# Cross-partition square sums for the q and k norms recast as split float32r matmuls, with the remainder formed on GpSimd

A Trainium2 kernel in raw Bass, reviewed for correctness before it was run.

## The reference

~~~python
import math
import jax, jax.numpy as jnp
from jax import lax
import numpy as np
D_MODEL = 1024
BATCH = 1
SEQ = 1024
DEPTH = 1
CTX_LEN = 256
GRID_W = 64
CHUNK = 64
NORM_EPS = 1e-6
GDN_HEADS = 4
GDN_DK = 128
GDN_DV = 128
GDN_QKV = 3 * GDN_HEADS * GDN_DK
GLA_HEADS = 4
GLA_DK = 64
GLA_DV = 128
GLA_RANK = 16
GLA_NORMALIZER = 16.0
D_FF = 2816
SPLITS = (GDN_HEADS * GDN_DK, GDN_HEADS * GDN_DK, GDN_HEADS * GDN_DV, GDN_HEADS * GDN_DV,
          2 * GDN_HEADS, 2 * GDN_HEADS,
          GLA_HEADS * GLA_DK, GLA_HEADS * GLA_DK, GLA_HEADS * GLA_DV, GLA_HEADS * GLA_DV, 2 * GLA_RANK)
D_IN_PROJ = sum(SPLITS)
MIX_WIDTH = GDN_HEADS * GDN_DV + GLA_HEADS * GLA_DV
kernel_name = "hybrid_gdn_gla_prefix_dit"
def _rms_norm(x, gain):
    xf = x.astype(jnp.float32)
    y = xf * lax.rsqrt(jnp.mean(xf * xf, axis=-1, keepdims=True) + NORM_EPS)
    return (y * gain).astype(x.dtype)
def _modulate(h, shift, scale):
    return h * (1.0 + scale) + shift
def _heads(t, n_heads):
    b, l, cdim = t.shape
    return t.reshape(b, l, n_heads, cdim // n_heads).transpose(0, 2, 1, 3)
def _merge_heads(t):
    b, h, l, d = t.shape
    return t.transpose(0, 2, 1, 3).reshape(b, l, h * d)
def _l2norm(t):
    return t * lax.rsqrt(jnp.sum(t * t, axis=-1, keepdims=True) + 1e-6)
def _flip(t):
    return jnp.flip(t, axis=2)
def _conv1d_centred(x, w):
    l = x.shape[1]
    xp = jnp.pad(x, ((0, 0), (1, 1), (0, 0)))
    return xp[:, :l] * w[0] + xp[:, 1:l + 1] * w[1] + xp[:, 2:] * w[2]
def _conv_grid_3x3(x, w, b):
    bsz, l, cdim = x.shape
    rows = l // GRID_W
    img = x.reshape(bsz, rows, GRID_W, cdim)
    out = lax.conv_general_dilated(img, w[:, :, None, :], window_strides=(1, 1), padding="SAME",
                                   dimension_numbers=("NHWC", "HWIO", "NHWC"), feature_group_count=cdim)
    return out.reshape(bsz, l, cdim) + b
def _to_chunks(t):
    b, h, l = t.shape[:3]
    t = t.reshape(b, h, l // CHUNK, CHUNK, *t.shape[3:])
    return jnp.moveaxis(t, 2, 0)
def _from_chunks(t):
    t = jnp.moveaxis(t, 0, 2)
    b, h, n, cs, d = t.shape
    return t.reshape(b, h, n * cs, d)
def _gdn_scan(q, k, v, g, beta, s0):
    q, k, v, g, beta = map(_to_chunks, (q, k, v, g, beta))
    dv = v.shape[-1]
    gc = jnp.cumsum(g, axis=-1)
    incl = jnp.tril(jnp.ones((CHUNK, CHUNK), dtype=bool))
    strict = jnp.tril(jnp.ones((CHUNK, CHUNK), dtype=bool), -1)
    diff = gc[..., :, None] - gc[..., None, :]
    decay = jnp.where(incl, jnp.exp(jnp.where(incl, diff, 0.0)), 0.0)
    kb = k * beta[..., None]
    lower = jnp.where(strict, jnp.einsum("nbhcd,nbhsd->nbhcs", kb, k) * decay, 0.0)
    rhs = jnp.concatenate([v * beta[..., None], kb * jnp.exp(gc)[..., None]], axis=-1)
    sol = lax.linalg.triangular_solve(jnp.eye(CHUNK, dtype=lower.dtype) + lower, rhs,
                                      left_side=True, lower=True, unit_diagonal=True)
    u, w = sol[..., :dv], sol[..., dv:]
    attn = jnp.einsum("nbhcd,nbhsd->nbhcs", q, k) * decay
    def step(S, xs):
        q_c, k_c, u_c, w_c, a_c, g_c = xs
        v_new = u_c - jnp.einsum("bhcd,bhde->bhce", w_c, S)
        o = (jnp.einsum("bhcd,bhde->bhce", q_c * jnp.exp(g_c)[..., None], S)
             + jnp.einsum("bhcs,bhse->bhce", a_c, v_new))
        g_last = g_c[..., -1:]
        S = S * jnp.exp(g_last)[..., None] + jnp.einsum(
            "bhcd,bhce->bhde", k_c * jnp.exp(g_last - g_c)[..., None], v_new)
        return S, o
    s_final, o = lax.scan(step, s0, (q, k, u, w, attn, gc))
    return _from_chunks(o), s_final
def _gla_scan(q, k, v, gk, s0):
    q, k, v, gk = map(_to_chunks, (q, k, v, gk))
    gc = jnp.cumsum(gk, axis=-2)
    incl = jnp.tril(jnp.ones((CHUNK, CHUNK), dtype=bool))[:, :, None]
    def step(S, xs):
        q_c, k_c, v_c, g_c = xs
        o_inter = jnp.einsum("bhcd,bhde->bhce", q_c * jnp.exp(g_c), S)
        diff = g_c[..., :, None, :] - g_c[..., None, :, :]
        dec = jnp.where(incl, jnp.exp(jnp.where(incl, diff, 0.0)), 0.0)
        attn = jnp.einsum("bhcd,bhsd,bhcsd->bhcs", q_c, k_c, dec)
        o = o_inter + jnp.einsum("bhcs,bhse->bhce", attn, v_c)
        g_last = g_c[..., -1:, :]
        S = S * jnp.exp(g_last)[..., 0, :, None] + jnp.einsum(
            "bhcd,bhce->bhde", k_c * jnp.exp(g_last - g_c), v_c)
        return S, o
    s_final, o = lax.scan(step, s0, (q, k, v, gc))
    return _from_chunks(o), s_final
def _bidirectional(scan_fn, lat_f, lat_b, ctx_f, ctx_b, s0):
    o_cf, s_cf = scan_fn(*ctx_f, s0)
    o_cb, s_cb = scan_fn(*[_flip(t) for t in ctx_b], s0)
    o_lf, _ = scan_fn(*lat_f, s_cf)
    o_lb, _ = scan_fn(*[_flip(t) for t in lat_b], s_cb)
    return o_lf + _flip(o_lb), o_cf + _flip(o_cb)
def _gdn_prepare(q, k, v, a, b, conv_w, a_log, dt_bias):
    qkv = jax.nn.silu(_conv1d_centred(jnp.concatenate([q, k, v], axis=-1), conv_w))
    q, k, v = jnp.split(qkv, 3, axis=-1)
    q = _l2norm(_heads(q, GDN_HEADS)) * (GDN_DK ** -0.5)
    k = _l2norm(_heads(k, GDN_HEADS))
    v = _heads(v, GDN_HEADS)
    bsz, l = a.shape[:2]
    a = a.reshape(bsz, l, 2, GDN_HEADS)
    g = -jnp.exp(a_log) * jax.nn.softplus(a + dt_bias)
    beta = jax.nn.sigmoid(b.reshape(bsz, l, 2, GDN_HEADS))
    return q, k, v, g.transpose(2, 0, 3, 1), beta.transpose(2, 0, 3, 1)
def _gla_prepare(q, k, v, lr, w_gk, b_gk):
    q = _heads(q, GLA_HEADS) * (GLA_DK ** -0.5)
    k = _heads(k, GLA_HEADS)
    v = _heads(v, GLA_HEADS)
    bsz, l = lr.shape[:2]
    lr = lr.reshape(bsz, l, 2, GLA_RANK)
    gk = jax.nn.log_sigmoid(jnp.einsum("blzr,zrc->zblc", lr, w_gk) + b_gk[:, None, None, :]) / GLA_NORMALIZER
    return q, k, v, _heads(gk[0], GLA_HEADS), _heads(gk[1], GLA_HEADS)
def _hybrid_mixer(h_lat, h_ctx, w_in, gdn_conv, gdn_a_log, gdn_dt_bias, gdn_norm,
                  gla_w_gk, gla_b_gk, gla_norm, w_out, with_ctx_out):
    idx = np.cumsum(SPLITS)[:-1].tolist()
    p_lat = jnp.split((h_lat @ w_in).astype(jnp.float32), idx, axis=-1)
    p_ctx = jnp.split((h_ctx @ w_in).astype(jnp.float32), idx, axis=-1)
    bsz = h_lat.shape[0]
    ql, kl, vl, gl, bl = _gdn_prepare(p_lat[0], p_lat[1], p_lat[2], p_lat[4], p_lat[5], gdn_conv, gdn_a_log, gdn_dt_bias)
    qc, kc, vc, gcx, bc = _gdn_prepare(p_ctx[0], p_ctx[1], p_ctx[2], p_ctx[4], p_ctx[5], gdn_conv, gdn_a_log, gdn_dt_bias)
    s0_a = jnp.zeros((bsz, GDN_HEADS, GDN_DK, GDN_DV), jnp.float32)
    o_a_lat, o_a_ctx = _bidirectional(
        _gdn_scan,
        (ql, kl, vl, gl[0], bl[0]), (ql, kl, vl, gl[1], bl[1]),
        (qc, kc, vc, gcx[0], bc[0]), (qc, kc, vc, gcx[1], bc[1]), s0_a)
    lq, lk, lv, lgf, lgb = _gla_prepare(p_lat[6], p_lat[7], p_lat[8], p_lat[10], gla_w_gk, gla_b_gk)
    cq, ck, cv, cgf, cgb = _gla_prepare(p_ctx[6], p_ctx[7], p_ctx[8], p_ctx[10], gla_w_gk, gla_b_gk)
    s0_b = jnp.zeros((bsz, GLA_HEADS, GLA_DK, GLA_DV), jnp.float32)
    o_b_lat, o_b_ctx = _bidirectional(
        _gla_scan,
        (lq, lk, lv, lgf), (lq, lk, lv, lgb),
        (cq, ck, cv, cgf), (cq, ck, cv, cgb), s0_b)
    def merge(o_a, z, o_b, gate, dtype):
        y_a = _merge_heads(_rms_norm(o_a, gdn_norm)) * jax.nn.silu(z)
        y_b = _merge_heads(_rms_norm(o_b, gla_norm)) * jax.nn.silu(gate)
        return (jnp.concatenate([y_a, y_b], axis=-1).astype(w_out.dtype) @ w_out).astype(dtype)
    y_lat = merge(o_a_lat, p_lat[3], o_b_lat, p_lat[9], h_lat.dtype)
    y_ctx = merge(o_a_ctx, p_ctx[3], o_b_ctx, p_ctx[9], h_ctx.dtype) if with_ctx_out else None
    return y_lat, y_ctx
def _conv_ffn(h, w_up, conv_w, conv_b, w_down, on_grid):
    u = h @ w_up
    u = _conv_grid_3x3(u, conv_w, conv_b) if on_grid else _conv1d_centred(u, conv_w[1]) + conv_b
    a, v = jnp.split(u, 2, axis=-1)
    return (jax.nn.silu(a) * v) @ w_down
def setup_inputs(seed: int = 0) -> dict:
    key = jax.random.key(seed)
    ks = jax.random.split(key, 24)
    n = jax.random.normal
    d = D_MODEL
    dt = jnp.exp(jax.random.uniform(ks[9], (DEPTH, 2, GDN_HEADS), minval=math.log(1e-3), maxval=math.log(0.1)))
    return {
        "x": n(ks[0], (BATCH, SEQ, d), jnp.float32),
        "c": n(ks[1], (BATCH, d), jnp.float32),
        "ctx": n(ks[2], (BATCH, CTX_LEN, d), jnp.float32),
        "c_ctx": n(ks[3], (d,), jnp.float32),
        "w_mod": n(ks[4], (DEPTH, d, 6 * d), jnp.float32) * d ** -0.5,
        "b_mod": n(ks[5], (DEPTH, 6 * d), jnp.float32) * 0.01,
        "norm1": 1.0 + 0.02 * n(ks[6], (DEPTH, d), jnp.float32),
        "w_in": n(ks[7], (DEPTH, d, D_IN_PROJ), jnp.float32) * d ** -0.5,
        "gdn_conv": n(ks[8], (DEPTH, 3, GDN_QKV), jnp.float32) * 3 ** -0.5,
        "gdn_a_log": jnp.log(jax.random.uniform(ks[10], (DEPTH, 2, GDN_HEADS), minval=1.0, maxval=16.0)),
        "gdn_dt_bias": dt + jnp.log(-jnp.expm1(-dt)),
        "gdn_norm": 1.0 + 0.02 * n(ks[11], (DEPTH, GDN_DV), jnp.float32),
        "gla_w_gk": n(ks[12], (DEPTH, 2, GLA_RANK, GLA_HEADS * GLA_DK), jnp.float32) * GLA_RANK ** -0.5,
        "gla_b_gk": 0.1 * n(ks[13], (DEPTH, 2, GLA_HEADS * GLA_DK), jnp.float32),
        "gla_norm": 1.0 + 0.02 * n(ks[14], (DEPTH, GLA_DV), jnp.float32),
        "w_out": n(ks[15], (DEPTH, MIX_WIDTH, d), jnp.float32) * MIX_WIDTH ** -0.5,
        "norm2": 1.0 + 0.02 * n(ks[16], (DEPTH, d), jnp.float32),
        "w_up": n(ks[17], (DEPTH, d, 2 * D_FF), jnp.float32) * d ** -0.5,
        "ffn_conv": n(ks[18], (DEPTH, 3, 3, 2 * D_FF), jnp.float32) / 3.0,
        "ffn_conv_b": 0.01 * n(ks[19], (DEPTH, 2 * D_FF), jnp.float32),
        "w_down": n(ks[20], (DEPTH, D_FF, d), jnp.float32) * D_FF ** -0.5,
        "final_norm": 1.0 + 0.02 * n(ks[21], (d,), jnp.float32),
    }
def reference(x, c, ctx, c_ctx, w_mod, b_mod, norm1, w_in, gdn_conv, gdn_a_log, gdn_dt_bias, gdn_norm,
              gla_w_gk, gla_b_gk, gla_norm, w_out, norm2, w_up, ffn_conv, ffn_conv_b, w_down, final_norm):
    sc_lat = jax.nn.silu(c)[:, None, :]
    sc_ctx = jax.nn.silu(c_ctx)
    for i in range(DEPTH):
        last = i == DEPTH - 1
        m_lat = jnp.split(sc_lat @ w_mod[i] + b_mod[i], 6, axis=-1)
        m_ctx = jnp.split(sc_ctx @ w_mod[i] + b_mod[i], 6, axis=-1)
        h_lat = _modulate(_rms_norm(x, norm1[i]), m_lat[0], m_lat[1])
        h_ctx = _modulate(_rms_norm(ctx, norm1[i]), m_ctx[0], m_ctx[1])
        y_lat, y_ctx = _hybrid_mixer(h_lat, h_ctx, w_in[i], gdn_conv[i], gdn_a_log[i], gdn_dt_bias[i], gdn_norm[i],
                                     gla_w_gk[i], gla_b_gk[i], gla_norm[i], w_out[i], not last)
        x = x + m_lat[2] * y_lat
        h_lat = _modulate(_rms_norm(x, norm2[i]), m_lat[3], m_lat[4])
        x = x + m_lat[5] * _conv_ffn(h_lat, w_up[i], ffn_conv[i], ffn_conv_b[i], w_down[i], True)
        if not last:
            ctx = ctx + m_ctx[2] * y_ctx
            h_ctx = _modulate(_rms_norm(ctx, norm2[i]), m_ctx[3], m_ctx[4])
            ctx = ctx + m_ctx[5] * _conv_ffn(h_ctx, w_up[i], ffn_conv[i], ffn_conv_b[i], w_down[i], False)
    return _rms_norm(x, final_norm)
_drawn_inputs = setup_inputs
def setup_inputs(seed=0):
    import zlib
    import numpy as np
    out = dict(_drawn_inputs(seed))
    spreads = {}
    factors = {'b_mod': 3.04,
     'norm1': 3.637,
     'gdn_norm': 22.363,
     'gla_b_gk': 2.762,
     'gla_norm': 25.128,
     'norm2': 14.099,
     'ffn_conv_b': 31.667,
     'final_norm': 7.215}
    for name, (base, spread) in spreads.items():
        noise = np.random.default_rng([zlib.crc32(name.encode()), seed]).standard_normal(out[name].shape)
        drawn = base * np.exp(spread * noise) if base else spread * noise
        out[name] = __import__('jax').numpy.asarray(drawn.astype(out[name].dtype))
    for name, factor in factors.items():
        out[name] = (out[name] * factor).astype(out[name].dtype)
    return out
~~~

## The kernel before

This version passed the check below.

Parts that the change does not touch are left out, as marked.

~~~python
from contextlib import ExitStack
import concourse.bass as bass
from concourse import mybir
F32 = mybir.dt.float32
F32R = mybir.dt.float32r
U8 = mybir.dt.uint8
BF16 = mybir.dt.bfloat16
ACT = mybir.ActivationFunctionType
ALU = mybir.AluOpType
AX_X = mybir.AxisListType.X
P = 128
D = 1024
KT = D // P
LAT = 1024
CTX = 256
TOK = LAT + CTX
NL = LAT // P
NC = CTX // P
NT = NL + NC
H = 4
HW = H * P
GRID = 64
ROWS = LAT // GRID
FF = 2816
FT = FF // P
EPS = 1e-6
LEVELS = 7
CV = 1 + LAT + 1 + CTX + 1
CO = CV - 2
CTX_AT = LAT + 1
ORDER = (8, 9, 0, 7, 1, 6, 2, 5, 3, 4)
SLOT = [ORDER.index(c) for c in range(NT)]
BATCHES = ((0, 4), (4, 4), (8, 2))
BLK = 32
BPITCH = BLK * P + BLK
SLABS = 2 * NT
# ... lines 37 to 42 left out
RANK = 16
BMOD, NORM1, NORM2, CONV, NGDN, NGLA, BGK, CLAT, CCTX, NPV = 0, 48, 56, 64, 100, 101, 102, 106, 114, 122
CTILES = 3 * H
NFC = 10 * 2 * FT // 4
# ... lines 47 to 62 left out
def program(nc, x, c, ctx, c_ctx, w_mod, b_mod, norm1, w_in, gdn_conv, gdn_a_log, gdn_dt_bias, gdn_norm,
            gla_w_gk, gla_b_gk, gla_norm, w_out, norm2, w_up, ffn_conv, ffn_conv_b, w_down, final_norm, out,
            stop=99):
    BASE = 16512
# ... lines 67 to 69 left out
    with es:
        sems = []
        def sem(name):
            sems.append(nc.alloc_semaphore(name))
# ... lines 74 to 78 left out
        PS = es.enter_context(nc.psum_tensor("PS", [P, 8, 512], F32))
# ... lines 80 to 88 left out
        ident = place("ident", [P, P], 0)
        ones = place("ones", [P, P], 0.5)
        tri = place("tri", [P, 2, P], 1)
        suf = place("suf", [P, 2, P], 2)
# ... lines 93 to 126 left out
        s_cst = sem("constants")
        s_pool = sem("pool_step")
        s_vt = sem("vectors_turned")
        s_vc = sem("vector_columns")
        s_sc = sem("silu_c")
        s_wm = [[sem(f"w_mod_in{i}{kh}") for kh in range(2)] for i in range(4)]
        s_mod = sem("modulation_ready")
        s_mp, s_mr, s_mt = sem("modulation_product"), sem("modulation_row"), sem("modulation_turned")
        mrow = place("mrow", [2, 4, 512], 190)
        s_gain = sem("gains_ready")
        s_xin = [sem(f"x_in{q}") for q in range(3)]
        s_qd = sem("masks_made")
        s_xs = sem("x_squares")
        s_xr = sem("x_rms")
        s_xi = sem("x_rstd")
        s_xn = sem("x_normed")
        s_xt = sem("x_turned")
        s_hta = sem("h_by_act")
        s_htv = sem("h_by_dve")
        s_wz = sem("wgk_zeroed")
        wmv = w_mod[0].rearrange("(k p) n -> p k n", p=P)
        x_tok, ctx_tok = x[0], ctx[0]
        wq = [place(f"wq{i}", [P, KT, P], 55 + 4 * i) for i in range(3)]
        raw = [place(f"raw{i}", [P, CV], 67 + 5.0625 * i) for i in range(3)]
        qT = place("qT", [P, H, LAT], 86)
        kT = place("kT", [P, H, CO], 102)
        vtok = place("vtok", [P, NT, HW], 122.25)
        cv = [place(f"cv{i}", [P, CO], 143 + 5.0625 * i) for i in range(3)]
        csq = place("csq", [P, CO], 159)
        crn = place("crn", [P, CO], 164.5)
        lrab = place("lrab", [48, TOK], 186)
        ztile = place("ztile", [P, 1032], 186)
        wm2 = [place(f"wm2{i}", [P, KT // 2, 512], 170 + 8 * i) for i in range(2)]
        macc = place("macc", [P, 8, 512], 191.84375)
        s_m2 = [sem(f"w_mod_rest_in{i}") for i in range(2)]
        s_ma, s_msp = sem("modulation_sum"), sem("modulation_sum_spilled")
        m_dram = nc.dram_tensor("modulation_spill", (P, 8, 512), F32, kind="Internal").ap()
        hT_dram = nc.dram_tensor("h_spill", (P, KT, LAT), F32, kind="Internal").ap()
        w_img = nc.dram_tensor("gdn_w_image", (SLABS * 16 * BPITCH,), F32, kind="Internal").ap()
        x_img = nc.dram_tensor("gdn_x_image", (SLABS * 16 * BPITCH,), F32, kind="Internal").ap()
        xt_img = nc.dram_tensor("gdn_xt_image", (SLABS * 16 * BPITCH,), F32, kind="Internal").ap()
        s_zt, s_zi, s_hs = sem("zero_tile"), sem("images_zeroed"), sem("h_spilled")
        wlr = place("wlr", [P, KT, 48], 83)
        wg0 = place("wg0", [P, KT, P], 142.25)
        s_wg0 = sem("first_gla_value_weights_in")
        s_lw = sem("w_lrab_in")
        s_lm_, s_le = sem("lrab_product"), sem("lrab_ready")
        s_pad = sem("pads_zero")
        s_win = [sem(f"w_qkv_in{i}") for i in range(3)]
        s_mm = [sem(f"qkv_products{i}") for i in range(3)]
        s_bank = [sem(f"qkv_banks_free{i}") for i in range(3)]
        s_raw = [sem(f"qkv_raw{i}") for i in range(3)]
        s_cs = [sem(f"conv_step{i}") for i in range(3)]
        s_sil = [sem(f"qkv_silu{i}") for i in range(3)]
        s_csq = [sem(f"qk_squares{i}") for i in range(2)]
        s_css = [sem(f"qk_square_sums{i}") for i in range(2)]
        s_qu = sem("q_unit_norm_used")
        s_cri = [sem(f"qk_inverse_norms{i}") for i in range(2)]
        s_vtt = sem("v_turned")
        win = w_in[0].rearrange("(k p) n -> p k n", p=P)
        BANK = (0, 2, 5)
        PARTS = (((0, 512), (512, 512)),) + (((0, 512), (512, 512), (1024, 256)),) * 2
# ... lines 189 to 191 left out
        with nc.Block() as block:
            @block.sync
            def _(sp):
# ... lines 195 to 236 left out
                for h in range(1, H):
                    load(h)
                    if h == 1:
                        sp.wait_ge(s_hta, 2 + NT)
                        sp.wait_ge(s_htv, 2 + NT)
                        sp.dma_start(hT_dram, hT[:, :, 0:LAT]).then_inc(s_hs, 16)
                    for i in range(4 * h - 1, min(4 * h + 3, 16)):
                        rest(i)
# ... lines 245 to 256 left out
            def _(g):
                g.memset(ident[:, :], 0.0).then_inc(s_pool, 1)
                g.memset(ones[:, :], 1.0).then_inc(s_pool, 1)
                g.memset(mtmp[:, :, :], 0.0).then_inc(s_pool, 1)
                g.memset(epsc[:, :], EPS).then_inc(s_pool, 1)
# ... lines 262 to 265 left out
                g.affine_select(out=ident[:, :], in_=ident[:, :], compare_op=ALU.not_equal, fill=1.0, base=0,
                                pattern=[[-1, P]], channel_multiplier=1).then_inc(s_cst, 1)
                for dst, base, step in ((tri[:, 0, :], 0, 1), (tri[:, 1, :], 0, -1), (suf[:, 0, :], -1, -1), (suf[:, 1, :], -1, 1)):
                    g.affine_select(out=dst, in_=ones[:, :], compare_op=ALU.is_ge, fill=0.0, base=base,
                                    pattern=[[step, P]], channel_multiplier=-step).then_inc(s_cst, 1)
                n = 4
                for lvl in range(LEVELS):
                    m = 1 << lvl
                    for side in range(2):
                        v = mtmp[:, side * LEVELS + lvl, :].rearrange("p (b h x) -> p b h x", h=2, x=m)[:, :, side, :]
                        lo = m if side == 0 else 0
                        src = ones[:, 0:64].rearrange("p (b x) -> p b x", x=m)
                        g.affine_select(out=v, in_=src, compare_op=ALU.is_ge, fill=0.0, base=-lo,
                                        pattern=[[-2 * m, 64 // m], [0, m]], channel_multiplier=1).then_inc(s_pool, 1)
                        n += 1
                        g.wait_ge(s_pool, n)
                        g.affine_select(out=v, in_=v, compare_op=ALU.is_ge, fill=0.0, base=lo + m - 1,
                                        pattern=[[2 * m, 64 // m], [0, m]], channel_multiplier=-1).then_inc(s_cst, 1)
                g.wait_ge(s_wz, 1)
                g.dma_start(wgk[0:RANK, 0, :], gla_w_gk[0, 0]).then_inc(s_wgk, 16)
                g.dma_start(wgk[RANK:2 * RANK, 1, :], gla_w_gk[0, 1]).then_inc(s_wgk, 16)
                for j in range(4):
                    lo, hi = j * NFC, min((j + 1) * NFC, 18 * FT)
                    g.dma_start(frow[0:hi - lo, j, :], fr[lo:hi, :]).then_inc(s_fv, 16)
                g.dma_start(frow[NFC - 2 * FT:NFC, 3, :], fb).then_inc(s_fv, 16)
                g.dma_start(hbias[:, 0, :], gdn_dt_bias.rearrange("o a b -> o (a b)").to_broadcast([P, 8])).then_inc(s_hb, 16)
                g.dma_start(hbias[:, 1, :], gdn_a_log.rearrange("o a b -> o (a b)").to_broadcast([P, 8])).then_inc(s_hb, 16)
                g.wait_ge(s_mp, 4)
                g.wait_ge(s_xn, NT)
                g.memset(ztile[:, :], 0.0).then_inc(s_zt, 1)
            @block.tensor
            def _(pe):
                pe.wait_ge(s_cst, 1)
                pe.wait_ge(s_vec, 9 * 16)
                pe.transpose(PS[:, 1, 0:NPV], vrow[0:NPV, :], ident[0:NPV, 0:NPV]).then_inc(s_vt, 1)
                pe.wait_ge(s_sc, 2)
                def turn_mods(v):
                    pe.wait_ge(s_mr, v + 1)
                    for j in range(4):
                        tr = pe.transpose(PS[:, 6, 2 * (4 * v + j):2 * (4 * v + j) + 2], mrow[0:2, v, j * P:(j + 1) * P], ident[0:2, 0:2])
                    tr.then_inc(s_mt, 1)
                for v in range(4):
                    if v == 2:
                        pe.wait_ge(s_fv, 5 * 16)
                        for j in range(4):
                            tr = pe.transpose(PS[:, 1, P + 0:P + NFC] if j == 0 else PS[:, 2, (j - 1) * P:(j - 1) * P + NFC],
                                              frow[0:NFC, j, :], ident[0:NFC, 0:NFC])
                        tr.then_inc(s_vt, 1)
                    if v >= 2:
                        pe.wait_ge(s_mr, v - 1)
                    for k in range(KT):
                        if k % 4 == 0:
                            pe.wait_ge(s_wm[v][k // 4], 16)
                        mm = pe.matmul(PS[0:2, 3 * (v % 2), :], scol[:, k, :], wm[v][:, k, :], start=(k == 0), stop=(k == KT - 1))
                    mm.then_inc(s_mp, 1)
                    if v:
                        turn_mods(v - 1)
                turn_mods(3)
                def turn(t):
                    u = t % 2
                    pe.wait_ge(s_xn, t + 1)
                    pe.wait_ge(s_hta, t + 1)
                    pe.wait_ge(s_htv, t + 1)
                    for k in range(KT):
                        tr = pe.transpose(PS[:, 4 + 2 * u + k // 4, (k % 4) * P:(k % 4 + 1) * P],
                                          xt[:, t, k * P:(k + 1) * P], ident[:, :])
                    tr.then_inc(s_xt, 1)
                def product(kind, h):
                    pe.wait_ge(s_win[kind], h * 16 + 16)
                    pe.wait_ge(s_bank[kind], h + 1)
                    for b, (t0, n) in enumerate(PARTS[kind]):
                        for k in range(KT):
                            mm = pe.matmul(PS[:, BANK[kind] + b, 0:n], wq[kind][:, k, :], hT[:, k, t0:t0 + n],
                                           start=(k == 0), stop=(k == KT - 1))
                    mm.then_inc(s_mm[kind], 1)
                def sums(kind, h):
                    pe.wait_ge(s_csq[kind], h + 1)
                    for b, (t0, n) in enumerate(PARTS[kind]):
                        c0 = t0 + (t0 == LAT)
                        mm = pe.matmul(PS[:, BANK[kind] + b, 0:n], ones[:, :], csq[:, c0:c0 + n], start=True, stop=True)
                    mm.then_inc(s_css[kind], 1)
                def turn_v(h):
                    pe.wait_ge(s_sil[2], h + 1)
                    for ch in range(NT):
                        c0 = ch * P + (ch >= NL)
                        tr = pe.transpose(PS[:, 5 + ch // 4, (ch % 4) * P:(ch % 4 + 1) * P], cv[2][:, c0:c0 + P], ident[:, :])
                    tr.then_inc(s_vtt, 1)
                def head(h, last_v):
                    product(0, h)
                    if last_v is not None:
                        turn_v(last_v)
                    product(1, h)
                    sums(0, h)
                    product(2, h)
                    sums(1, h)
                turn(0)
                pe.wait_ge(s_mod, 1)
                for t in range(1, 4):
                    turn(t)
                pe.wait_ge(s_hta, 6)
                pe.wait_ge(s_htv, 6)
                def first(kind, b, turns):
                    t0, n = PARTS[kind][b]
                    pe.wait_ge(s_win[kind], 16)
                    for k in range(KT):
                        if k % 2 == 1 and k // 2 < len(turns):
                            turn(turns[k // 2])
                        mm = pe.matmul(PS[:, BANK[kind] + b, 0:n], wq[kind][:, k, :], hT[:, k, t0:t0 + n], start=(k == 0), stop=(k == KT - 1))
                    return mm
                first(0, 0, ())
# ... lines 376 to 400 left out
            def _(a):
# ... lines 402 to 416 left out
                        ev = a.activation(hT[:, k, t * P:(t + 1) * P], PS[:, 4 + 2 * u, k * P:(k + 1) * P], ACT.Identity,
                                          scale=gain[:, row * KT + k:row * KT + k + 1], bias=mods[:, k, row:row + 1])
                    ev.then_inc(s_hta, 1)
                for q, (t0, t1) in enumerate(((0, 4), (4, NL), (NL, NT))):
                    a.wait_ge(s_xin[q], 16)
                    for t in range(t0, t1):
                        squares(t)
                    root0(t0, t1)
                    if q == 0:
                        a.wait_ge(s_gain, 1)
                    for t in range(t0, t1):
                        h_tile(t)
                a.sem_inc(s_bank[0], 1)
                a.sem_inc(s_bank[1], 1)
                def evac(kind, h):
                    a.wait_ge(s_mm[kind], h + 1)
                    if kind == 2:
                        a.wait_ge(s_pad, 1)
                    b = BANK[kind]
                    ev = a.activation(raw[kind][:, 1:1 + LAT], PS[:, b:b + 2, :].rearrange("p a n -> p (a n)"), ACT.Copy)
                    if kind:
                        ev = a.activation(raw[kind][:, 2 + LAT:2 + LAT + CTX], PS[:, b + 2, 0:CTX], ACT.Copy)
                    ev.then_inc(s_raw[kind], 1)
                def silu(kind, h):
                    n = CO if kind else LAT
                    a.wait_ge(s_cs[kind], h * 3 + 3)
                    a.activation(cv[kind][:, 0:n], cv[kind][:, 0:n], ACT.Silu).then_inc(s_sil[kind], 1)
                    if kind < 2:
                        a.wait_ge(s_sil[kind], h + 1)
                        a.activation(csq[:, 0:n], cv[kind][:, 0:n], ACT.Square).then_inc(s_csq[kind], 1)
                def root(kind, h):
                    a.wait_ge(s_css[kind], h + 1)
                    if kind:
                        a.wait_ge(s_qu, h + 1)
                    b = BANK[kind]
                    ev = a.activation(crn[:, 0:LAT], PS[:, b:b + 2, :].rearrange("p a n -> p (a n)"), ACT.Sqrt, bias=epsc[:, :])
                    if kind:
                        ev = a.activation(crn[:, CTX_AT:CO], PS[:, b + 2, 0:CTX], ACT.Sqrt, bias=epsc[:, :])
                        ev.then_inc(s_bank[kind], 1)
                    else:
                        ev.then_inc(s_bank[kind], 1)
                def head(h, u):
                    evac(0, h)
                    silu(0, h)
                    evac(1, h)
                    root(0, h)
                    silu(1, h)
                    evac(2, h)
                    root(1, h)
                    silu(2, h)
                for h in range(H):
                    head(h, 0)
                a.wait_ge(s_zi, 320)
                for b, (t0, w) in enumerate(PARTS[1]):
                    a.wait_ge(s_lm_, b + 1)
                    a.activation(lrab[:, t0:t0 + w], PS[0:48, b, 0:w], ACT.Copy).then_inc(s_le, 1)
            @block.vector
            def _(v):
                v.sem_inc(s_htv, 2)
                v.wait_ge(s_vt, 1)
                v.tensor_copy(vcol[:, 0:NPV], PS[:, 1, 0:NPV]).then_inc(s_vc, 1)
# ... lines 478 to 525 left out
                for kind in range(3):
                    v.memset(raw[kind][:, 0:1], 0.0)
                    v.memset(raw[kind][:, 1 + LAT:2 + LAT], 0.0)
                    z = v.memset(raw[kind][:, CV - 1:CV], 0.0)
                z.then_inc(s_pad, 1)
                v.wait_ge(s_pad, 1)
                def conv(kind, h):
                    n = CO if kind else LAT
                    v.wait_ge(s_raw[kind], h + 1)
                    v.tensor_scalar(cv[kind][:, 0:n], raw[kind][:, 1:1 + n], tap(1, kind, h), None, ALU.mult).then_inc(s_cs[kind], 1)
# ... lines 536 to 539 left out
                def unit(kind, h):
                    v.wait_ge(s_bank[kind], h + 2)
                    for c0, n in ((0, LAT), (CTX_AT, CTX))[:1 + kind]:
                        ri = v.reciprocal(crn[:, c0:c0 + n], crn[:, c0:c0 + n])
                    ri.then_inc(s_cri[kind], 1)
                    v.wait_ge(s_cri[kind], h + 1)
                    dst = (qT, kT)[kind]
                    for c0, n in ((0, LAT), (CTX_AT, CTX))[:1 + kind]:
                        mu = v.scalar_tensor_tensor(out=dst[:, at(h, 1), c0:c0 + n].rearrange("p a n -> p (a n)"), in0=cv[kind][:, c0:c0 + n],
                                                    scalar=(P ** -0.5 if kind == 0 else 1.0), in1=crn[:, c0:c0 + n],
                                                    op0=ALU.mult, op1=ALU.mult)
                    if kind == 0:
# ... lines 552 to 594 left out
        def scan(eng, body):
            for i in range(NC):
                body(i, i, False)
            with eng.Fori(0, NL) as i:
                body(i, i + NC, True)
        def slab(m, d):
            m0, n = BATCHES[m // 4]
# ... lines 602 to 611 left out
        gvtok = place("gvtok", [P, NT, HW], 122.25)
        gq = place("gq", [P, 2, LAT], 197)
        ws = [wg0, place("ws1", [P, KT, P], 146.25)]
        ga = place("ga", [P, TOK], 150.25)
        GR = [[place(f"GR{u}{d}", [P, HW], (155.25, 159.25, 79)[u] + 2 * d) for d in range(2)] for u in range(3)]
# ... lines 617 to 626 left out
        v_dram = nc.dram_tensor("v_spill", (NT, P, HW), F32, kind="Internal").ap()
        a_dram = nc.dram_tensor("gdn_a_spill", (NL, 2, P, HW), F32, kind="Internal").ap()
        gc_rows = nc.dram_tensor("gdn_gc_rows", (2, NT, HW), F32, kind="Internal").ap()
        nb_rows = nc.dram_tensor("gdn_beta_rows", (SLABS * HW,), F32, kind="Internal").ap()
# ... lines 631 to 645 left out
        UNITS = []
# ... lines 647 to 653 left out
        UNIT = {u: n for n, u in enumerate(UNITS)}
        WCOL = [GV0 + j * P for j in range(H)] + [GQ0 + j * P for j in range(4)]
        STEPS_S = 2 + 2 * (BLK - 1)
# ... lines 657 to 661 left out
        XT = [[place(f"XT{u}{d}", [P, HW], 15 + 4 * u + 2 * d) for d in range(2)] for u in range(3)]
        X = [[place(f"X{u}{d}", [P, HW], 27 + 4 * u + 2 * d) for d in range(2)] for u in range(2)]
        W = [[place(f"W{u}{d}", [P, HW], 35 + 4 * u + 2 * d) for d in range(2)] for u in range(2)]
        A = [[place(f"A{u}{d}", [P, HW], 43 + 4 * u + 2 * d) for d in range(2)] for u in range(2)]
# ... lines 666 to 668 left out
        S = [place(f"S{d}", [P, HW], 51 + 2 * d) for d in range(2)]
        E = [[place(f"E{u}{d}", [P, HW], 142.25 + 4 * u + 2 * d) for d in range(2)] for u in range(2)]
        V = [[place(f"V{u}{d}", [P, HW], 150.25 + 4 * u + 2 * d) for d in range(2)] for u in range(2)]
# ... lines 672 to 677 left out
        og_dram = nc.dram_tensor("og_spill", (LAT, HW), F32, kind="Internal").ap()
# ... lines 679 to 686 left out
        KC = [[place(f"KC{i}{d}", [P, 2, P], (195, 205)[i] + d) for d in range(2)] for i in range(NC)]
        EC = [[place(f"EC{i}{d}", [P, 2, 1], 175.75 + 0.0625 * i + 0.03125 * d) for d in range(2)] for i in range(NC)]
        s_ca, s_ce = sem("context_k_args"), sem("context_k_factors")
        s_yz, s_hot = sem("y_zeroed"), sem("one_hot_zeroed")
        s_ogs = nc.alloc_semaphore("gdn_out_spilled")
# ... lines 692 to 710 left out
        with nc.Block() as block:
            @block.sync
            def _(sp):
# ... lines 714 to 776 left out
                def prep_in(t):
                    u = t % 2
                    for d in range(2):
                        sl = slab(SLOT[chunk_of(d, t)[0]], d)
                        if t >= 2:
                            sp.wait_ge(s_y2[d], t - 1)
                        sp.dma_start(heads(x_of(t, d)[:, :]), tile_of(x_img, sl)).then_inc(l_x[u][d], 16)
                        sp.dma_start(heads(w_of(t, d)[:, :]), tile_of(w_img, sl)).then_inc(l_w[u][d], 16)
                        if t >= 3:
                            sp.wait_ge(s_vn[d], t - 2)
                        sp.dma_start(heads(xt_of(t, d)[:, :]), tile_of(xt_img, sl)).then_inc(l_xt[t % 3][d], 16)
                def scan_in(t):
                    u = t % 2
# ... lines 790 to 830 left out
            def _(pe):
                def unit(n, q0=0, q1=4):
# ... lines 833 to 837 left out
                    if kind == "D":
                        d, p = divmod(j, 2)
                        mm = pe.matmul(PS[:, o, 0:w], wgk[:, d, p * P:(p + 1) * P], lrab[0:32, t0:t0 + w], start=True, stop=True)
                    else:
                        wt = weight_of(kind, j)
# ... lines 843 to 859 left out
                def keys(m):
# ... lines 861 to 864 left out
                    for h in range(H):
                        ks = kT[:, h, at_:at_ + P]
                        mm = pe.matmul(PS[:, 4 + m % 2, h * P:(h + 1) * P], ks, ks, start=True, stop=True)
                    mm.then_inc(s_kk, 1)
                    if m >= NC:
                        if m >= NC + 2:
                            pe.wait_ge(s_a[1], m - NC - 1)
                        for h in range(H):
                            mm = pe.matmul(PS[:, 6 + m % 2, h * P:(h + 1) * P], kT[:, h, at_:at_ + P], qT[:, h, at_:at_ + P],
                                           start=True, stop=True)
                        mm.then_inc(s_kq, 1)
                for m, c in enumerate(ORDER):
# ... lines 877 to 880 left out
                for kind, m in ((0, tri), (1, suf)):
                    for d in range(2):
                        mm = pe.matmul(PS[:, 3, (2 * kind + d) * 40:(2 * kind + d + 1) * 40].rearrange("p (c h) -> p c h", h=H),
                                       m[:, d, :], gdec[:, :, 4 * d:4 * d + 4], start=True, stop=True)
                mm.then_inc(s_gm, 1)
                unit(UNIT[("V", 0, 0)], 3, 4)
# ... lines 887 to 920 left out
                def y32(t, d):
# ... lines 922 to 926 left out
                    for h in range(H):
                        for q in range(2):
                            b0, b1 = blocks(q, d)
                            mm = pe.matmul(PS[b1, 4 * d + 3, h * BLK:(h + 1) * BLK], w_of(t, d)[b0, at_h(h, b1)], x_of(t, d)[b0, at_h(h, b0)],
                                           start=True, stop=True)
                    mm.then_inc(s_y[d], 1)
                def p32(t, d):
# ... lines 934 to 936 left out
                    for h in range(H):
                        for q in range(2):
                            b0, b1 = blocks(q, d)
                            pe.matmul(PS[b0, 4 * d + 3, 256 + h * BLK:256 + (h + 1) * BLK], Ys[d][b1, h * BLK:(h + 1) * BLK],
                                      xt[b1, at_h(h, b1)], start=True, stop=True)
                    b0, b1 = blocks(d, d)
                    for h in range(H):
# ... lines 944 to 1034 left out
            def _(a):
# ... lines 1036 to 1125 left out
                def whole(t, d):
                    r = slice(64 * d, 64 * d + 64)
                    a.wait_ge(s_p2[d], t + 1)
                    a.activation(heads(xt_of(t, d)[r, :])[:, :, 64 - 64 * d:128 - 64 * d],
                                 PS[r, 4 * d + 3, 256:512].rearrange("p (h x) -> p h x", h=H), ACT.Copy).then_inc(s_x2[d], 1)
                def decayed(t, d):
                    m = SLOT[chunk_of(d, t)[0]]
# ... lines 1133 to 1143 left out
                def vcopy(t, d):
                    a.wait_ge(s_vn[d], t + 1)
                    if t > NC:
                        a.wait_ge(s_o[d], t - NC)
                    a.activation(Vn[d][:, :], PS[:, 4 * d + 2, :], ACT.Copy).then_inc(s_vc[d], 1)
                def each(op, t):
                    for d in range(2):
# ... lines 1151 to 1171 left out
            def _(g):
# ... lines 1173 to 1184 left out
                def turned(b):
# ... lines 1186 to 1191 left out
                    g.tensor_tensor(st[0:n, :, :], so[b % 2][0:n, :, :].rearrange("p a b -> p b a"),
                                    ones[0:n, 0:BLK].unsqueeze(1).to_broadcast([n, BLK, BLK]), ALU.mult).then_inc(s_st, 1)
                clear(0)
                clear(1)
# ... lines 1196 to 1222 left out
                def context_args(i):
# ... lines 1224 to 1226 left out
                    for d in range(2):
                        at_ = (NL + (i if d == 0 else NC - 1 - i)) * P
                        last = at_ + (P - 1 if d == 0 else 0)
                        g.tensor_tensor(KC[i][d][:, :, :], gP[:, d, :, last:last + 1].to_broadcast([P, 2, P]),
                                        gP[:, d, :, at_:at_ + P], ALU.subtract).then_inc(s_ca, 1)
                def context_keys(i):
                    g.wait_ge(s_ce, 2 * i + 2)
# ... lines 1234 to 1247 left out
            def _(v):
# ... lines 1249 to 1253 left out
                def decay(j):
                    d, p = divmod(j, 2)
                    z = gP[:, d, p, :]
                    v.wait_ge(s_za, 3 * j + 3)
                    v.scalar_tensor_tensor(out=z, in0=z, scalar=0.0, in1=ga[:, :], op0=ALU.min, op1=ALU.subtract).then_inc(s_zs, 1)
                    v.wait_ge(s_zs, 2 * j + 1)
                    zv = z if d == 0 else gP[:, d, p, ::-1]
# ... lines 1261 to 1427 left out
        AT = place("AT", [P, HW], 104)
# ... lines 1429 to 1446 left out
        TORD = (3, 4, 2, 1, 0, 5, 6, 7)
# ... lines 1448 to 1450 left out
        ND = LEVELS + 1
# ... lines 1452 to 1457 left out
        x1_dram = nc.dram_tensor("x1_spill", (LAT, D), F32, kind="Internal").ap()
# ... lines 1459 to 1480 left out
        W_AT = (175, 15)
# ... lines 1482 to 1490 left out
        mrow_dram = nc.dram_tensor("modulation_row", (4 * D,), F32, kind="Internal").ap()
# ... lines 1492 to 1506 left out
        HALF = LAT // 2
        TT = HALF // P
# ... lines 1509 to 1511 left out
        RAW_AT, HI_W_AT = (175, 187, 151, 163), (179, 143, 155, 167)
        HI_A_AT, LO_A_AT = (183, 147, 159, 171), (185, 149, 161, 173)
# ... lines 1514 to 1542 left out
        TAPS = [j for j in range(9) if j != 4]
# ... lines 1544 to 1549 left out
        with nc.Block() as block:
# ... lines 1551 to 1645 left out
            def _(g):
                g.sem_inc(s_lK, 1)
                g.sem_inc(s_lp, 1)
                def k_args(i):
                    for d in range(2):
# ... lines 1651 to 1654 left out
                        g.tensor_tensor(Ek[d][:, :, :], gP[:, d, :, at(last, 1)].to_broadcast([P, 2, P]),
                                        gP[:, d, :, at(at_, P)], ALU.subtract).then_inc(s_da[d], 1)
                def decayed(i):
                    for d in range(2):
# ... lines 1659 to 1666 left out
                def body(i, t):
                    gf, gb, kk = (gP[:, 0, :, at(i * P, P)], gP[:, 1, :, at(i * P, P)], gk[:, :, at(i * P, P)])
                    for l in range(LEVELS + 1):
                        if l < LEVELS:
# ... lines 1671 to 1675 left out
                            g.tensor_tensor(e[:, :, :, 1, :], borders(gb, 1, m, nb), halves(gb, m)[:, :, :, 1, :],
                                            ALU.subtract).then_inc(s_lk, 1)
                        if l >= 1:
                            g.wait_ge(s_lx, i * LEVELS + l)
# ... lines 1680 to 1690 left out
                def low(f):
                    for k in range(2):
                        g.wait_ge(s_wh[k], f + 1)
                        g.tensor_tensor(wlo[k][f % 2][:, :, :], wu[k][f % 2][:, :, :], whi[k][f % 2][:, :, :],
                                        ALU.subtract).then_inc(s_wl[k], 1)
                def add(t):
                    g.wait_ge(s_xr[t % 2], 16 * (t // 2) + 16)
                    g.wait_ge(s_5x, t + 1)
                    g.tensor_tensor(xr[t % 2][:, :], xr[t % 2][:, :], gy[:, :], ALU.add).then_inc(s_5a, 1)
                def h2_low(t):
                    g.wait_ge(s_hh, t + 1)
                    g.tensor_tensor(h2lo[:, TORD[t], :, :], h2T[:, TORD[t], :, :], h2hi[:, TORD[t], :, :], ALU.subtract).then_inc(s_hlp, 1)
                for t in range(NL):
                    add(t)
# ... lines 1705 to 1717 left out
                for i in range(HEAD7):
                    g.wait_ge(s_7h, i + 1)
                    g.tensor_tensor(wrlo[i][:, :], wr[i][:, :], wrhi[i][:, :], ALU.subtract)
                    g.wait_ge(s_7ah, i + 1)
                    g.tensor_tensor(alo[i][:, :], act[i][:, 0:HALF], ahi[i][:, :], ALU.subtract).then_inc(s_7lp, 1)
                gated(FT - 1)
            @block.tensor
            def _(pe):
# ... lines 1726 to 1740 left out
                GATE_FIRST = (None, None, (0, 0, 3), (0, 3, 6), (0, 6, 8), (1, 0, 2), (1, 2, 4))
                GATE_AT = (None, (0, 0, 3), (0, 3, 6), (0, 6, 8), (1, 0, 2), (1, 2, 4), None)
                GATE_LAST = (None, (0, 0, 3), (0, 3, 6), (0, 6, 8), (1, 0, 3), (1, 3, 6), (1, 6, 8))
# ... lines 1744 to 1937 left out
            def _(a):
# ... lines 1939 to 1943 left out
                def gate_copy(n, half):
                    a.wait_ge(s_m4, 2 * n + half + 1)
                    a.activation(sz[:, 4 * half:4 * half + 4, n, :], PS[:, 3, :].rearrange("p (t x) -> p t x", x=P), ACT.Copy).then_inc(s_c4, 1)
                def k_factor(d, i):
                    a.wait_ge(s_da[d], i + 1)
                    a.activation(Ek[d][:, :, :], Ek[d][:, :, :], ACT.Exp, scale=1.0 / 16).then_inc(s_dk[d], 1)
                def k_copies(t):
                    a.wait_ge(s_t2[1], t + 1)
                    for d in range(2):
                        a.wait_ge(s_t2[d], t + 1)
                        a.activation(Kdt[d][:, :, :].rearrange("p a n -> p (a n)"), PS[:, 2, 2 * d * P:2 * (d + 1) * P], ACT.Copy).then_inc(s_kd2[d], 1)
                def body(i, t):
                    for l in range(LEVELS):
# ... lines 1957 to 1981 left out
                def high(f):
                    for k in range(2):
                        a.wait_ge(s_6w[k][f % 2], 16 * (f // 2) + 16)
                        a.activation(whi[k][f % 2][:, :, :], wu[k][f % 2][:, :, :], ACT.Copy).then_inc(s_wh[k], 1)
                def centre(k, f):
                    b = 4 * (f % 2) + 2 * k
# ... lines 1988 to 2006 left out
                def w_high(k):
                    a.wait_ge(s_wo[k], 16)
                    a.activation(wohi[:, k, :], wo[:, k, :], ACT.Copy).then_inc(s_woh, 1)
                def y_high(t):
                    a.wait_ge(s_5e, t + 1)
                    if t >= 2:
                        a.wait_ge(s_5w, t - 1)
                    a.activation(yhi[t % 2][:, :, :], yT[t % 2][:, :, :], ACT.Copy).then_inc(s_5h, 1)
                def h2_evac(t):
                    a.wait_ge(s_5u, t + 1)
# ... lines 2017 to 2021 left out
                def h2_high(t):
                    a.wait_ge(s_5vv, t + 1)
                    a.wait_ge(s_5va, t + 1)
                    a.activation(h2hi[:, TORD[t], :, :], h2T[:, TORD[t], :, :], ACT.Copy).then_inc(s_hh, 1)
                def second(t):
                    a.wait_ge(s_5a, t + 1)
# ... lines 2028 to 2069 left out
                def high7(i):
                    f, u, p = i % FT, i % NB7, i // FT
                    a.wait_ge(s_7w[u], 16 * (i // NB7) + 16)
                    a.activation(wrhi[u][:, :], wr[u][:, :], ACT.Copy).then_inc(s_7h, 1)
                    a.wait_ge(s_6g, f + 1)
                    a.activation(ahi[u][:, :], act[f][:, p * HALF:(p + 1) * HALF], ACT.Copy).then_inc(s_7ah, 1)
                def silu(f):
                    a.wait_ge(s_6v[0], f + 1)
# ... lines 2078 to 2107 left out
            def _(v):
# ... lines 2109 to 2120 left out
                def q_args(l, at_):
# ... lines 2122 to 2126 left out
                    v.tensor_tensor(e[:, :, :, 0, :], halves(gb, m)[:, :, :, 0, :], borders(gb, 1, m, nb),
                                    ALU.subtract).then_inc(s_lq, 1)
                def add_o(d, i, seed):
                    c, at_ = cols(d, i, True)
# ... lines 2131 to 2222 left out
                def y_low(t):
                    v.wait_ge(s_5h, t + 1)
                    v.tensor_tensor(ylo[t % 2][:, :, :], yT[t % 2][:, :, :], yhi[t % 2][:, :, :], ALU.subtract).then_inc(s_5l, 1)
                def residual(t):
                    b = (2, 6)[t % 2]
# ... lines 2228 to 2250 left out
                def w_low(half, k):
                    c = slice(half * 512, (half + 1) * 512)
                    v.wait_ge(s_woh, k + 1)
                    v.tensor_tensor(wolo[:, k, c], wo[:, k, c], wohi[:, k, c], ALU.subtract).then_inc(s_wolv[half], 1)
                for k in range(KT):
                    w_low(0, k)
# ... lines 2257 to 2290 left out
                v.wait_ge(s_hh, NL)
                v.tensor_tensor(h2lo[:, NL - 1, :, :], h2T[:, NL - 1, :, :], h2hi[:, NL - 1, :, :], ALU.subtract).then_inc(s_hlv, 1)
                def taps(k, f):
                    b = 4 * (f % 2) + 2 * k
# ... lines 2295 to 2310 left out
                def low7(i):
# ... lines 2312 to 2315 left out
                    v.tensor_tensor(alo[u][:, :], act[f][:, p * HALF:(p + 1) * HALF], ahi[u][:, :],
                                    ALU.subtract).then_inc(s_7lv, 1)
                def gate7(t):
                    u = t % TT
# ... lines 2320 to 2354 left out
_INS = ["x", "c", "ctx", "c_ctx", "w_mod", "b_mod", "norm1", "w_in", "gdn_conv", "gdn_a_log", "gdn_dt_bias", "gdn_norm",
        "gla_w_gk", "gla_b_gk", "gla_norm", "w_out", "norm2", "w_up", "ffn_conv", "ffn_conv_b", "w_down", "final_norm"]
def kernel(**inputs):
# ... lines 2358 to 2363 left out
    for name in _INS:
        a = _np.ascontiguousarray(inputs[name])
        arrays[f"in_{name}_dram"] = a
        args.append(nc.dram_tensor(f"in_{name}_dram", a.shape, _mybir.dt.from_np(a.dtype), kind="ExternalInput").ap())
    args.append(nc.dram_tensor("out_0_dram", (1, LAT, D), F32, kind="ExternalOutput").ap())
# ... lines 2369 to 2372 left out
~~~

## The change

The l2 norms of q and k sum squares over 128 partitions with a ones matmul, until now in plain float32. This version splits each square into a float32r high part, rounded by a ScalarE copy, and a float32r remainder, subtracted on the otherwise idle GpSimd queue. Two float32r matmuls against a float32r view of `ones` accumulate into the same PSUM bank, which keeps close to float32 accuracy at a cheaper matmul dtype. No new SBUF is needed: the high part lies over `raw`, the remainder over `csq`, and `ones_r` over `ones`.

~~~diff
--- before.py
+++ after.py
@@ -153,8 +153,13 @@
         vtok = place("vtok", [P, NT, HW], 122.25)
         cv = [place(f"cv{i}", [P, CO], 143 + 5.0625 * i) for i in range(3)]
         csq = place("csq", [P, CO], 159)
         crn = place("crn", [P, CO], 164.5)
+        ones_r = place("ones_r", [P, P], 0.5, F32R)
+        sqhi = [place(f"sqhi{i}", [P, CV], 67 + 5.0625 * i, F32R) for i in range(2)]
+        sqlo = place("sqlo", [P, CO], 159, F32R)
+        s_csh = [sem(f"qk_squares_high{i}") for i in range(2)]
+        s_csl = [sem(f"qk_squares_low{i}") for i in range(2)]
         lrab = place("lrab", [48, TOK], 186)
         ztile = place("ztile", [P, 1032], 186)
         wm2 = [place(f"wm2{i}", [P, KT // 2, 512], 170 + 8 * i) for i in range(2)]
         macc = place("macc", [P, 8, 512], 191.84375)
@@ -292,8 +297,14 @@
                 g.dma_start(hbias[:, 1, :], gdn_a_log.rearrange("o a b -> o (a b)").to_broadcast([P, 8])).then_inc(s_hb, 16)
                 g.wait_ge(s_mp, 4)
                 g.wait_ge(s_xn, NT)
                 g.memset(ztile[:, :], 0.0).then_inc(s_zt, 1)
+                for h in range(H):
+                    for kind in range(2):
+                        g.wait_ge(s_csh[kind], h + 1)
+                        for c0, w in ((0, LAT), (CTX_AT, CTX))[:1 + kind]:
+                            sl = g.tensor_tensor(sqlo[:, c0:c0 + w], csq[:, c0:c0 + w], sqhi[kind][:, 1 + c0:1 + c0 + w], ALU.subtract)
+                        sl.then_inc(s_csl[kind], 1)
             @block.tensor
             def _(pe):
                 pe.wait_ge(s_cst, 1)
                 pe.wait_ge(s_vec, 9 * 16)
@@ -338,12 +349,13 @@
                             mm = pe.matmul(PS[:, BANK[kind] + b, 0:n], wq[kind][:, k, :], hT[:, k, t0:t0 + n],
                                            start=(k == 0), stop=(k == KT - 1))
                     mm.then_inc(s_mm[kind], 1)
                 def sums(kind, h):
-                    pe.wait_ge(s_csq[kind], h + 1)
+                    pe.wait_ge(s_csl[kind], h + 1)
                     for b, (t0, n) in enumerate(PARTS[kind]):
                         c0 = t0 + (t0 == LAT)
-                        mm = pe.matmul(PS[:, BANK[kind] + b, 0:n], ones[:, :], csq[:, c0:c0 + n], start=True, stop=True)
+                        pe.matmul(PS[:, BANK[kind] + b, 0:n], ones_r[:, :], sqhi[kind][:, 1 + c0:1 + c0 + n], start=True, stop=False)
+                        mm = pe.matmul(PS[:, BANK[kind] + b, 0:n], ones_r[:, :], sqlo[:, c0:c0 + n], start=False, stop=True)
                     mm.then_inc(s_css[kind], 1)
                 def turn_v(h):
                     pe.wait_ge(s_sil[2], h + 1)
                     for ch in range(NT):
@@ -443,8 +455,12 @@
                     a.activation(cv[kind][:, 0:n], cv[kind][:, 0:n], ACT.Silu).then_inc(s_sil[kind], 1)
                     if kind < 2:
                         a.wait_ge(s_sil[kind], h + 1)
                         a.activation(csq[:, 0:n], cv[kind][:, 0:n], ACT.Square).then_inc(s_csq[kind], 1)
+                        a.wait_ge(s_csq[kind], h + 1)
+                        for c0, w in ((0, LAT), (CTX_AT, CTX))[:1 + kind]:
+                            sh = a.activation(sqhi[kind][:, 1 + c0:1 + c0 + w], csq[:, c0:c0 + w], ACT.Copy)
+                        sh.then_inc(s_csh[kind], 1)
                 def root(kind, h):
                     a.wait_ge(s_css[kind], h + 1)
                     if kind:
                         a.wait_ge(s_qu, h + 1)
~~~

## The check

The check is the build for the chip, then a run in the instruction-level simulator with its race detector on. The run must end, and the outputs must be finite and agree with the reference within bounds. The ways it can end:

A. it passes
B. a data race: two accesses to the same memory (SBUF, PSUM or DRAM) that nothing orders, a PSUM bank conflict among them
C. a semaphore race: a wait that different increments can meet, or an increment or clear that is not ordered with a wait and can change what the wait sees
D. deadlock or hang: instructions wait on each other for ever, whether the build finds the cycle, the simulator stops, or the run times out
E. NaN or inf turns up in an output or on the way
F. wrong values: finite, but they differ from the reference by more than the check allows
G. a read of memory that was never written or still holds another tile's data, or an access out of bounds
H. the build refuses the kernel: no space, an operand or instruction that the hardware rules do not allow, or a check of the builder such as low-precision accumulation
I. the chip stops the program with an error

## The review, before the run

**High part over `raw[kind]`.** ScalarE writes `sqhi[kind]` only after `a.wait_ge(s_cs[kind], h * 3 + 3)`. The third convolution step is then complete and VectorE has finished reading `raw[kind]` for this head.

The pads are zeroed once and must survive all four heads. They sit at columns 0, 1025 and 1282. The copies write 1..1024 and, for k, from 1 + 1025 = 1026 to 1281. No pad is touched, and the next head's convolution still finds zeros.

The next overwrite is `evac(kind, h+1)`. ScalarE has by then passed `a.wait_ge(s_css[kind], h + 1)` in `root(kind, h)`. That follows the PE reads, which follow `pe.wait_ge(s_csl[kind], h + 1)`, so GpSimd's read of `sqhi` is ordered too.

**Remainder over `csq`.**
- The copy waits `s_csq[kind] >= h + 1`, so Square has landed.
- GpSimd waits `s_csh[kind] >= h + 1` before it overwrites `csq`, so the copy has finished reading. For k the increment is on the second copy; the engine is FIFO, and `evac` already relies on this.
- The subtraction is in place at identical columns, with no shift.
- The next Square into `csq` is `silu(1, h)` after `root(0, h)`, or `silu(0, h+1)` after `root(1, h)`. Both roots wait for the sums that read `sqlo`.
- The second subtraction's completion therefore covers the first.

**Counts.** `s_csq`, `s_csh` and `s_csl` each gain one per kind per head, ending at 4. Every wait is h + 1 with a single producer. All four new semaphores come from `sem()`, so they join the list that the block manages.

**Deadlock.** GpSimd's order (h; kind 0, then 1) matches ScalarE's. `sums(0, h)` needs `silu(0, h)`, which depends on `product(0, h)`, earlier on PE. `sums(1, h)` needs `silu(1, h)`, which needs `root(0, h)` and thus `sums(0, h)`, also earlier. The loop starts after the waits on `s_mp` and `s_xn`. Those are early work, and the `ztile` memset still precedes the loop.

**PSUM.** Both matmuls of a part target the same bank and columns, with start/stop True/False then False/True. `evac` emptied that bank earlier in ScalarE order, and the chain through `s_csh` and `s_csl` carries that to PE. Bank use is unchanged.

**Columns and initialisation.** The PE reads `sqlo` at 0..1023 and 1025..1280, and `sqhi` one column later, which is exactly what was written. Column 1024 of `csq` is never consumed. Sizes are 512 and 256, within one bank.

**Addresses.** `sqhi` takes CV × 4 = 5132 bytes inside the 5184-byte pitch. `sqlo` ends near 164.0 KiB, before `crn` at 164.5. The added life of `raw[0:2]` ends at `sums(1, 3)`; no visible tail placement of this block uses 67 to 77 KiB.

**Numerics.** The high part plus the rounded remainder retains nearly all of the float32 value, 1.0 is exact, and PSUM accumulates in fp32. The later stage already appears to use this recipe: `ahi`, `alo` and `wrhi` are spaced as 4-byte tensors, with a Copy for the high part and a GpSimd subtraction for the low.

**Least trusted: the float32r operands at the build.** `ones_r` has no writer under its own name; its bytes come from the float32 memset of `ones`. A verifier that wants float32r operands produced as float32r could object. By bytes the memory is initialised, and the memset is ordered before PE through `s_cst`.

The moving operands also start on odd words: `sqhi` at column 1 and `sqlo` at 1025. The Trainium skill's SBUF page asks only for element-size alignment, which 4 bytes satisfies. `place` must accept a dtype as its fourth argument; that line is not shown, but other dtypes are imported.

Chances: A 74%, B 5%, C 1%, D 2%, E 1%, F 4%, G 3%, H 9%, I 1%.

Forecast: A.

## The result

The version read memory that it had not written, or went out of bounds.

~~~text
RuntimeError: Attempt to read data for sbuf tensor ones_r_101 (id: 58) accessed memory that's potentially conflicting with
  - ones_50 (line 68, 
~~~

## The repair

A later version passed the same check. Against the failing version:

~~~diff
--- before.py
+++ after.py
@@ -148,21 +148,22 @@
         x_tok, ctx_tok = x[0], ctx[0]
         wq = [place(f"wq{i}", [P, KT, P], 55 + 4 * i) for i in range(3)]
         raw = [place(f"raw{i}", [P, CV], 67 + 5.0625 * i) for i in range(3)]
         qT = place("qT", [P, H, LAT], 86)
         kT = place("kT", [P, H, CO], 102)
         vtok = place("vtok", [P, NT, HW], 122.25)
         cv = [place(f"cv{i}", [P, CO], 143 + 5.0625 * i) for i in range(3)]
         csq = place("csq", [P, CO], 159)
         crn = place("crn", [P, CO], 164.5)
-        ones_r = place("ones_r", [P, P], 0.5, F32R)
+        ones_r = place("ones_r", [P, P], 158.25, F32R)
         sqhi = [place(f"sqhi{i}", [P, CV], 67 + 5.0625 * i, F32R) for i in range(2)]
         sqlo = place("sqlo", [P, CO], 159, F32R)
+        s_onr = sem("rounded_ones")
         s_csh = [sem(f"qk_squares_high{i}") for i in range(2)]
         s_csl = [sem(f"qk_squares_low{i}") for i in range(2)]
         lrab = place("lrab", [48, TOK], 186)
         ztile = place("ztile", [P, 1032], 186)
         wm2 = [place(f"wm2{i}", [P, KT // 2, 512], 170 + 8 * i) for i in range(2)]
         macc = place("macc", [P, 8, 512], 191.84375)
         s_m2 = [sem(f"w_mod_rest_in{i}") for i in range(2)]
         s_ma, s_msp = sem("modulation_sum"), sem("modulation_sum_spilled")
         m_dram = nc.dram_tensor("modulation_spill", (P, 8, 512), F32, kind="Internal").ap()
@@ -344,18 +345,19 @@
                 def product(kind, h):
                     pe.wait_ge(s_win[kind], h * 16 + 16)
                     pe.wait_ge(s_bank[kind], h + 1)
                     for b, (t0, n) in enumerate(PARTS[kind]):
                         for k in range(KT):
                             mm = pe.matmul(PS[:, BANK[kind] + b, 0:n], wq[kind][:, k, :], hT[:, k, t0:t0 + n],
                                            start=(k == 0), stop=(k == KT - 1))
                     mm.then_inc(s_mm[kind], 1)
                 def sums(kind, h):
+                    pe.wait_ge(s_onr, 1)
                     pe.wait_ge(s_csl[kind], h + 1)
                     for b, (t0, n) in enumerate(PARTS[kind]):
                         c0 = t0 + (t0 == LAT)
                         pe.matmul(PS[:, BANK[kind] + b, 0:n], ones_r[:, :], sqhi[kind][:, 1 + c0:1 + c0 + n], start=True, stop=False)
                         mm = pe.matmul(PS[:, BANK[kind] + b, 0:n], ones_r[:, :], sqlo[:, c0:c0 + n], start=False, stop=True)
                     mm.then_inc(s_css[kind], 1)
                 def turn_v(h):
                     pe.wait_ge(s_sil[2], h + 1)
                     for ch in range(NT):
@@ -538,18 +540,19 @@
                 for t in range(NL, NT):
                     h_tile(t)
                 v.sem_inc(s_bank[2], 1)
                 v.wait_ge(s_xt, NT)
                 for kind in range(3):
                     v.memset(raw[kind][:, 0:1], 0.0)
                     v.memset(raw[kind][:, 1 + LAT:2 + LAT], 0.0)
                     z = v.memset(raw[kind][:, CV - 1:CV], 0.0)
                 z.then_inc(s_pad, 1)
+                v.tensor_copy(ones_r[:, :], ones[:, :]).then_inc(s_onr, 1)
                 v.wait_ge(s_pad, 1)
                 def conv(kind, h):
                     n = CO if kind else LAT
                     v.wait_ge(s_raw[kind], h + 1)
                     v.tensor_scalar(cv[kind][:, 0:n], raw[kind][:, 1:1 + n], tap(1, kind, h), None, ALU.mult).then_inc(s_cs[kind], 1)
                     for j in (0, 2):
                         v.wait_ge(s_cs[kind], h * 3 + (1 if j == 0 else 2))
                         v.scalar_tensor_tensor(out=cv[kind][:, 0:n], in0=raw[kind][:, j:j + n], scalar=tap(j, kind, h),
                                                in1=cv[kind][:, 0:n], op0=ALU.mult, op1=ALU.add).then_inc(s_cs[kind], 1)
~~~

## Which parts matter

Each of these was run through the same check:

- only the part of the repair at lines 157 to 160 (from `ones_r = place("ones_r", [P, P], 0.5, F32R)`) of the failing version: read memory that it had not written, or went out of bounds, as before
- the repair without its part at lines 353 to 353 (from `pe.wait_ge(s_csl[kind], h + 1)`) of the failing version: passed the check
- the repair without its part at lines 547 to 547 (from `v.wait_ge(s_pad, 1)`) of the failing version: deadlocked ("DeadlockException: Deadlock detected! / simulate(): machine quiescent with 31 timeline(s) still parked — deadlock: /   core 0 I-1011: parked on SemWait { wait: SyncWait { sync_type: semaphore, id: 171, ant_name: Some("qk_square_sums0"), wait_mode: sem_ge_imm, wait_value: Some(1), wait_reg: None }, receive_overhead_ns: 8 }")

## Why

**The fault.** One line causes it: `ones_r = place("ones_r", [P, P], 0.5, F32R)`. It declares a second tensor at the address of `ones = place("ones", [P, P], 0.5)`. The only write to those bytes in the lines shown is GpSimd's `g.memset(ones[:, :], 1.0)`, made through `ones`. No instruction in the change writes `ones_r`. Its only appearances after the declaration are the two matmuls in `sums`, which read `ones_r[:, :]` as the stationary operand.

**How the message arises.** The simulator records which tensor last wrote a stretch of SBUF, and here it refuses the read through another tensor. The memset makes the 512 bytes per partition at 0.5 KiB the property of `ones`. At the first matmul that loads `ones_r[:, :]`, those bytes still belong to `ones`. The message, as far as it is printed, names this pair: a read for `ones_r_101` conflicting with `ones_50`. Values and ordering play no part in it.

**Why the other two aliases differ.** `sqhi[kind]` lies over `raw[kind]`, and `sqlo` lies over `csq`. Each is written under its own name before it is read: `sqhi` by the ScalarE Copy, `sqlo` by GpSimd's subtraction. PE reads only the columns written. The repair leaves both placements alone and passes, so overlaying as such is accepted.

**What the repair does.**
- `v.tensor_copy(ones_r[:, :], ones[:, :]).then_inc(s_onr, 1)` gives `ones_r` a writer of its own. This is the cure.
- The new address, 158.25, keeps the two tensors apart. `cv[2]` starts at 153.125 KiB and holds 1281 × 4 = 5124 bytes, so it ends near 158.13. `ones_r` takes 158.25 to 158.75, and `csq` starts at 159.
- `pe.wait_ge(s_onr, 1)` orders PE after the copy explicitly.

**What the part runs decide.** The move with its semaphore, but without the copy, still gave the unwritten-read result. At 158.25 nothing shown writes under the name `ones_r` either.

Leaving out PE's wait passed. In code order the copy stands on VectorE before the convolutions. PE reaches the sums through `s_cs`, `s_csq`, `s_csh` and `s_csl`, so the chain already places PE behind the copy. The wait is a safeguard that this check does not need.

Leaving out the copy but keeping the wait deadlocked. PE stops in `sums` at `pe.wait_ge(s_onr, 1)`, before the matmul that increments `s_css[0]`. The wait in `root(0, 0)`, `a.wait_ge(s_css[kind], h + 1)`, stands later in the chain and needs that increment. The parked wait on `qk_square_sums0` for 1 is this one, as far as the lines shown tell. No instruction is left that increments `s_onr`.

**Cure or silence.** For the checker's rule it is a real cure: the bytes PE reads are produced under the name it reads. As to the values, it copies 1.0 to another place.

**Not settled.** The move was never removed alone. Copying onto the same bytes would hand them to `ones_r`, while a later block still reads `ones[0:n, 0:BLK]`. By the same rule that read should then be refused (not run). Nor do the runs show whether the checker also wants a float32r operand to be produced as float32r, since the copy satisfies both demands at once.

## On a chip

Probably only the checker objects: the bytes at 0.5 KiB already hold the 1.0 that the memset wrote long before the sums, and the Trainium skill's SBUF page says an operand is encoded as a start address with steps and counts, so a tensor's name does not reach the chip. This rests on that page and the code; no chip run is shown, and how TensorE treats float32r weights written as float32 is not shown.

## The review in hindsight

The review stood on the right spot and chose the wrong letter. It wrote "`ones_r` has no writer under its own name; its bytes come from the float32 memset of `ones`", and named this the least trusted place. It then closed the suspicion with "By bytes the memory is initialised". That step assumed that the simulator asks whether bytes were written, not which tensor wrote them. Its remaining doubt went to a build verifier (H at 9%), and G got 3%.

The code offered a test. Three aliases are added, and for each one the first access can be looked up. `sqhi` is first written by the ScalarE Copy and `sqlo` by the GpSimd subtraction. `ones_r` is first touched by a matmul read. One alias out of three with no write before its read should have moved the weight to G.

Its checks of the pads, the counts, the order of the engines and the PSUM groups agree with the repaired version, which keeps all of them and passes.

## What to carry to other kernels

When a change lays a new tensor over an old one to view it in another dtype, find the first access through the new name. If that access is a read like the one of this matmul's stationary operand, the simulator refuses it, even though the bytes hold the right values under the old name. Give the alias a write of its own, such as a copy, check that every reader is ordered after that write, and give the alias a place of its own if the old name is read again later without first being written again under the old name. Moving the tensor or adding a semaphore wait without that write does not help: the first still reads unwritten memory, and a wait that only the missing copy would meet deadlocks.
